# A change to a kernel

A Trainium2 kernel in raw Bass. Each change is traced through the code before it is run; then its result is given, and at the end why.

## The inputs

From the reference program:

~~~python
D_MODEL = 1024
BATCH = 1
SEQ = 512
DEPTH = 1
PLE_DIM = 256
M_HEADS = 4
M_HEAD_DIM = 128
M_WIDTH = M_HEADS * M_HEAD_DIM
M_CONV = 4
M_CHUNK = 64
DA_HEADS = 4
DA_HEAD_DIM = 64
DA_V_DIM = 2 * DA_HEAD_DIM
DA_QK_WIDTH = DA_HEADS * 2 * DA_HEAD_DIM
DA_WIDTH = DA_HEADS * DA_V_DIM
Q_BLOCK = 128
REL_BUCKETS = 32
REL_MAX_DIST = 128
D_FF = 2816
FFN_CONV = 3
N_BRANCHES = 2
EPS = 1e-6
NEG_BIG = -1e30
SPLITS = (M_WIDTH, M_WIDTH, M_WIDTH, M_WIDTH, M_HEADS, M_HEADS,
          DA_QK_WIDTH, DA_QK_WIDTH, DA_WIDTH, N_BRANCHES * D_MODEL)
IN_COLS = sum(SPLITS)
_first_inputs = first_inputs
DEPTH_2 = 2
N_MIXERS = 3
BLOCK = 128
NORM_EPS = 1e-6
SB_HEADS = 16
SB_HEAD_DIM = 64
SB_WIDTH = SB_HEADS * SB_HEAD_DIM
MLA_HEADS = 8
MLA_NOPE_DIM = 128
MLA_ROPE_DIM = 64
MLA_QK_DIM = MLA_NOPE_DIM + MLA_ROPE_DIM
MLA_V_DIM = 128
MLA_Q_RANK = 256
MLA_KV_RANK = 128
MLA_WIDTH = MLA_HEADS * MLA_V_DIM
ROPE_THETA = 10000.0
SWA_HEADS = 16
SWA_KV_HEADS = 4
SWA_HEAD_DIM = 64
H_A = 8
def setup_inputs(seed=0):
    out = dict(first_inputs(seed))
    for name, value in second_inputs(seed + 1).items():
        if name != "x":
            out[name + "_2"] = value
    for name, value in third_inputs(seed + 2).items():
        if name != "x":
            out[name + "_3"] = value
    return out
def setup_inputs(seed=0):
    import zlib
    import numpy as np
    out = dict(_drawn_inputs(seed))
    spreads = {}
    factors = {'m_conv_b': 7.518,
     'norm_ple_g': 8.0,
     'l0_norm_2': 8.0,
     'l1_norm_2': 8.0,
     'l1_q_a_norm_2': 8.0,
     'l1_kv_a_norm_2': 8.0,
     'l1_q_head_norm_2': 8.0,
     'l1_k_head_norm_2': 8.0,
     'norm_post_g_3': 23.424,
     'b_ada_3': 8.0,
     'norm_pre_g_3': 8.0,
     'sgu_ln_g_3': 6.527,
     'sgu_ln_b_3': 6.444,
     'sgu_b_3': 6.519,
     'fox_b_f_3': 3.939,
     'gnorm_a_g_3': 5.737,
     'gnorm_b_g_3': 5.94}
    for name, (base, spread) in spreads.items():
        noise = np.random.default_rng([zlib.crc32(name.encode()), seed]).standard_normal(out[name].shape)
        drawn = base * np.exp(spread * noise) if base else spread * noise
        out[name] = __import__('jax').numpy.asarray(drawn.astype(out[name].dtype))
    for name, factor in factors.items():
        out[name] = (out[name] * factor).astype(out[name].dtype)
    return out
~~~

## The kernel

This version passes the check below. Parts that the changes do not touch are left out, as marked.

~~~python
from contextlib import ExitStack
import numpy as np
import concourse.bass as bass
from concourse import mybir
F32 = mybir.dt.float32
F32R = mybir.dt.float32r
ALU = mybir.AluOpType
ACT = mybir.ActivationFunctionType
AX = mybir.AxisListType
P = 128
S = 512
D = 1024
DT = D // P
NQ = S // P
PANEL = 2048
D_FF = 2816
FT = D_FF // P
CH = FT // 2
M_HEADS, M_W, M_CONV = 4, 512, 4
DA_HEADS, DA_W, DA_D = 4, 512, 64
LAM_INIT = 0.2
REL_BUCKETS, REL_MAX_DIST = 32, 128
SB_HEADS, SB_D = 16, 64
SB_PAIRS = SB_HEADS // 2
MLA_HEADS, MLA_ROPE = 8, 64
MLA_QK = 128 + MLA_ROPE
Q_RANK, KV_RANK = 256, 128
FOX_HEADS, FOX_D = 8, 64
EPS = 1e-6
NEG = -1e30
NREL = P + S
BLK = [S - P * i for i in range(NQ)]
OFF = [0, 512, 896, 1152]
ZOFF = [0, 512, 1024, 896]
STRIPS = sum(BLK)
NADA = 36
PCOLS = dict(
# ... lines 38 to 41 left out
CCOLS = dict(ident=128, ones=128, tri=128, nots=128, neg=128, causal=128, trig=512)
NCONR = 640
def offsets(cols):
    at, out = 0, {}
    for name, n in cols.items():
        out[name] = at
        at += n
    return out, at
POFF, NPAR = offsets(PCOLS)
COFF, NCON = offsets(CCOLS)
G_IF, G_VM, G_OG, G_MQK = 0, 1, 3, 5
G_VD, G_DQK = 9, 11
G_MERGE, G_OUT1, G_FFN1 = 15, 27, 31
G_PLE = G_FFN1 + 3 * CH
G_PGATE = G_PLE + 1
G_SBV = G_PGATE + 4
G_SBG, G_SBQK, G_OUT2 = G_SBV + 4, G_SBV + 8, G_SBV + 16
G_LAT = G_OUT2 + 4
G_MLG, G_MLV, G_MLH, G_OUT3 = G_LAT + 2, G_LAT + 6, G_LAT + 7, G_LAT + 15
G_FFN2 = G_OUT3 + 4
G_U = G_FFN2 + 3 * CH
G_VG, G_FV, G_FF, G_FQK, G_OUT4 = G_U + 2, G_U + 4, G_U + 6, G_U + 7, G_U + 11
G_FFN3 = G_OUT4 + 4
NPANEL = G_FFN3 + 3 * CH
ARENA_N = 17472
def build(nc, x_in, p_in, par_in, con_in, hot_in, rows_in, sguw_in, w_in, ada_in, rel_tmp, out, stage):
    with ExitStack() as ctx:
        def sb(name, shape, dt=F32):
            return ctx.enter_context(nc.sbuf_tensor(name, shape, dt))
        sems = {}
        def sem(name):
            if name not in sems:
                sems[name] = ctx.enter_context(nc.semaphore(name))
            return sems[name]
        X = sb("X", [P, DT, S])
        HH = sb("HH", [P, DT, S], F32R)
        HL = sb("HL", [P, DT, S], F32R)
        YH = sb("YH", [P, DT, S], F32R)
        YL = sb("YL", [P, DT, S], F32R)
        WT = [sb(f"WT{i}", [P, PANEL]) for i in range(2)]
        WH = [sb(f"WH{i}", [P, PANEL], F32R) for i in range(2)]
        WL = [sb(f"WL{i}", [P, PANEL], F32R) for i in range(2)]
        PAR = sb("PAR", [P, NPAR])
        CON = sb("CON", [P, NCON])
        CONR = sb("CONR", [P, NCONR], F32R)
        LBH = sb("LBH", [P, STRIPS], F32R)
        LBL = sb("LBL", [P, STRIPS], F32R)
        MOD = sb("MOD", [P, 72])
        COLS = sb("COLS", [P, 64])
        ARENA = sb("ARENA", [P, ARENA_N])
        PS = ctx.enter_context(nc.psum_tensor("PS", [P, 8, S], F32))
        PSF = PS[:, :, :].rearrange("p b n -> p (b n)")
        def par(name, i=0, rows=slice(0, P)):
            return PAR[rows, bass.ds(POFF[name] + i, 1)]
        def con(name):
            return CON[:, COFF[name]:COFF[name] + CCOLS[name]]
        IDENT, ONES, CAUSAL, NEGM = (con(n) for n in ("ident", "ones", "causal", "neg"))
        IDENT_R, ONES_R, TRI_R, NOTS_R, NEGM_R = (CONR[:, COFF[n]:COFF[n] + P] for n in ("ident", "ones", "tri", "nots", "neg"))
        def pick(h, k):
            return CON[0:k, COFF["ident"] + h:COFF["ident"] + h + 1].to_broadcast([k, P])
        class Carve:
            def __init__(self, at=0):
                self.at = at
            def __call__(self, n):
                piece = ARENA[:, self.at:self.at + n]
                self.at += n
                assert self.at <= ARENA_N, self.at
                return piece
            def tiles(self, k, n=S):
                return self(k * n).rearrange("p (k n) -> p k n", k=k)
        a = Carve(ARENA_N - 9 * S)
        NT, NRS = a.tiles(8), a(S)
        a = Carve()
        VM, OG, QB, KB = a.tiles(NQ, M_W), a.tiles(4), a.tiles(2), a.tiles(2)
        AMB, ARG, CQ, HB = a(STRIPS), a(STRIPS), a.tiles(2), a.tiles(2)
        SQB, EGB, RSB, TB = a(S), a(S), a(S), a(S)
        LROW = [a(S) for _ in range(6)]
        a = Carve()
        VD, BT, QB_, KB_ = a.tiles(NQ, DA_W), a.tiles(4), a.tiles(2), a.tiles(2)
        SS, AJ, AT, HB_ = a.tiles(4), a.tiles(2), a.tiles(2), a.tiles(2)
        SQB_, RSB_, TB_, HOT = a(S), a(S), a(S), a(2 * NREL)
        a = Carve()
        GS, MIX, MT = a.tiles(4), a.tiles(8), a.tiles(2)
        a = Carve()
        CV, GE, GT = a.tiles(4), a.tiles(2), a.tiles(2)
        ada_at = a.at
        ADA = [a(2048) for _ in range(3)]
        PIN = a.tiles(2)
        ACC = ARENA[:, ada_at:ada_at + DT * S].rearrange("p (k n) -> p k n", k=DT)
        a = Carve()
        PPR, PSG = a.tiles(8), a.tiles(2)
        a = Carve()
        SV, SG, SQ_, SK_ = a.tiles(NQ, D), a.tiles(8), a.tiles(2), a.tiles(2)
        AZ, LB, ST = [a(STRIPS) for _ in range(2)], [a(STRIPS) for _ in range(2)], a(S)
        a = Carve()
        LV, LG, SQR = a.tiles(NQ, D), a.tiles(8), a.tiles(4)
        RAW = QKT0 = a.tiles(4)
        QKT = [QKT0, a.tiles(4)]
        RK, KBASE = a(S), a(S)
        PB, PT = a.tiles(2), a.tiles(2)
        RQ = PB[:, 0, :]
        a = Carve()
        GSQ = ARENA[:, 0:8 * S].rearrange("p (k n) -> p k n", k=8)
        UG, VGT, FV = a.tiles(4), a.tiles(NQ, 512), a.tiles(NQ, 512)
        LNB, SGW, SGB = a.tiles(2), a(1024).rearrange("p (h i) -> p h i", h=8), a(512).rearrange("p (q i) -> p q i", q=4)
        YA, YB = a.tiles(4), a.tiles(4)
        FQ, FK = a.tiles(2), a.tiles(2)
        PB_, PT_ = a.tiles(2), a.tiles(2)
        NCUM = a(S)
        STAT = a(64)
        n_panels = [G_MERGE, G_PLE, G_SBV, G_LAT, G_FFN2, NPANEL][stage]
        block = ctx.enter_context(nc.Block())
        def psb(b, rows=slice(0, P)):
            return PS[rows, b, :]
# ... lines 156 to 161 left out
            def panel(g, s):
                sp.wait_ge(sem("w_lo"), g - 1)
                sp.dma_start(WT[s][:, :], w_in[bass.ds(g, 1)].rearrange("a p n -> (a p) n")).then_inc(sem(f"w_dma{s}"), 16)
# ... lines 165 to 177 left out
            def store():
                sp.wait_ge(sem("x_final"), 1)
                sp.dma_start(out, X[:, :, :]).then_inc(sem("out_dma"), 16)
                sp.wait_ge(sem("out_dma"), 16)
            def ada(aidx, s, first=False):
                if not first:
                    sp.wait_ge(sem("ada_used"), aidx - 2)
                sp.dma_start(ADA[s], ada_in[bass.ds(aidx, 1)].rearrange("a p n -> (a p) n")).then_inc(sem(f"ada_dma{s}"), 16)
# ... lines 186 to 207 left out
        def _(pool):
            def low(g, s):
                pool.wait_ge(sem("w_hi"), g + 1)
                nc.gpsimd.tensor_tensor(WL[s][:, :], WT[s][:, :], WH[s][:, :].bitcast(F32),
                                        ALU.subtract).then_inc(sem("w_lo"), 1)
            last = n_panels
            with pool.Fori(0, last // 2) as i:
                low(2 * i, 0)
                low(2 * i + 1, 1)
            if last % 2:
                low(last - 1, 0)
        @block.tensor
        def _(pe):
            n = dict(phase=0, sq=0, h=0, pending=False)
            tiles = [0]
            def end_phase():
                n["phase"] += 1
                pe.drain().then_inc(sem("phase_end"), 1)
                pe.wait_ge(sem("phase_end"), 3 * n["phase"])
            def open_panel(g):
                pe.wait_ge(sem("w_lo"), g + 1)
                return g
            def take():
                t = tiles[0]
                tiles[0] += 1
                b = t % 2
                if t >= 2:
                    pe.wait_ge(sem(f"a_free{b}"), t // 2)
                return b
            def exact3(o, w, r, first, last):
                i0 = nc.tensor.matmul(o, w[0], r[0], start=first, stop=False, skip_group_check=True)
                nc.tensor.matmul(o, w[0], r[1], start=False, stop=False, skip_group_check=True)
                i2 = nc.tensor.matmul(o, w[1], r[0], start=False, stop=last, skip_group_check=True)
                return i0, i2
            def wtile(s, kt, ncol, k, c0, c1, base=0):
                w = lambda t: t[s][:, base + k * ncol + c0:base + k * ncol + c1]
                return w(WH), w(WL)
            def used(g, i0):
                if not (isinstance(g, int) and g == 0):
                    i0.then_inc(sem("w_used"), 1)
            def feature_tiles(g, s, kt, ncol, rh, rl, cols, base=0, first_of_panel=True, bank=None, done="a_done"):
                for j, c in enumerate(cols):
                    b = take() if bank is None else bank(j)
                    for k in range(kt):
                        if kt == DT:
                            h_tile(k)
                        i0, i2 = exact3(psb(b), wtile(s, kt, ncol, k, c, c + P, base), (rh(k), rl(k)), k == 0, k == kt - 1)
                        if first_of_panel and j == 0 and k == 0:
                            used(g, i0)
                    i2.then_inc(sem(done), 1)
# ... lines 258 to 273 left out
            def square(k):
                pe.wait_ge(sem("sq_ready"), n["sq"] + k + 1)
                i = nc.tensor.matmul(psb(3), ONES, NT[:, k, :], start=k == 0, stop=k == DT - 1, skip_group_check=True)
                if k == DT - 1:
                    i.then_inc(sem("ms_ready"), 1)
                    n["sq"] += DT
            def norm(first=0, ready=True):
                for k in range(first, DT):
                    square(k)
                if ready:
                    n["pending"] = True
            def h_tile(k):
                if n["pending"]:
                    pe.wait_ge(sem("h_ready"), n["h"] + k + 1)
                    if k == DT - 1:
                        n["pending"] = False
                        n["h"] += DT
            def panel_h(g):
                open_panel(g)
                feature_tiles(g, g % 2, 8, 256, h_hi, h_lo, (0, P))
            def v_panel(g):
                open_panel(g)
                token_tiles(g, g % 2, 8, 256, 256, (HH, HL))
            def out_gemm(g0, ready=True):
                for g in range(g0, g0 + 4):
                    open_panel(g)
                    feature_tiles(g, g % 2, 8, 256, y_hi, y_lo, (0, P))
                    if g > g0:
                        square(2 * (g - g0) - 2)
                        square(2 * (g - g0) - 1)
                norm(first=6, ready=ready)
# ... lines 305 to 440 left out
                def down(c, s, last=False):
                    g = g0 + 3 * c + 4 - (2 if last else 0)
                    open_panel(g)
                    pe.wait_ge(sem("g_ready"), down0 + c + 1)
                    for j in range(8):
                        b = 4 + j % 4
                        pe.wait_ge(sem("b_read"), b0 + 8 * c + j + 1)
                        for k in range(2):
                            i0, i2 = exact3(psb(b), wtile(s, 2, D, k, P * j, P * j + P), (YH[:, k, :], YL[:, k, :]), k == 0, k == 1)
                            if j == 0 and k == 0:
                                used(g, i0)
                        i2.then_inc(sem("b_done"), 1)
                def ada(aidx0, step=0):
                    for q in range(3):
                        s = q
                        pe.wait_ge(sem(f"ada_dma{s}"), 16 * (aidx0 // 3 + 1) if isinstance(aidx0, int) else 16 * step + 16)
                        for col in range(2):
                            for k in range(8):
                                m = nc.tensor.matmul(PS[:, 2, bass.ds(2 * (aidx0 + q) + col, 1)], ADA[s][:, 256 * k + P * col:256 * k + P * col + P],
                                                     COLS[:, 8 + k:9 + k], start=k == 0, stop=k == 7, skip_group_check=True)
                        m.then_inc(sem("ada_used"), 1)
# ... lines 462 to 500 left out
            for p in range(SB_PAIRS):
# ... lines 502 to 504 left out
                for i in (0, 1, 3, 2):
                    for e in range(2):
                        b0, r = 2 + 3 * e, slice(64 * e, 64 * e + 64)
                        z = PSF[:, S * b0 + ZOFF[i]:S * b0 + ZOFF[i] + BLK[i]]
                        nc.tensor.matmul(z, SK_[r, p % 2, P * i:P * (i + 1)], SQ_[r, p % 2, P * i:S], start=i != 3, stop=False,
                                         skip_group_check=True)
                for e in range(2):
                    for i in range(NQ):
                        o = S * (2 + 3 * e) + ZOFF[i]
                        m = nc.tensor.matmul(PSF[:, o:o + P], IDENT_R, NOTS_R, start=False, stop=False, skip_group_check=True)
                    m.then_inc(sem("z_ready"), 1)
                if p < SB_PAIRS - 1:
                    panel_h(G_SBQK + p + 1)
                for e in range(2):
# ... lines 519 to 521 left out
                    for i in range(NQ):
                        for j in range(i, NQ):
                            o = S * b0 + ZOFF[i] + P * (j - i)
                            for part in (LBH, LBL):
                                m = nc.tensor.matmul(PSF[:, o:o + BLK[j]], TRI_R if j == i else ONES_R, part[:, ZOFF[j]:ZOFF[j] + BLK[j]],
                                                     start=False, stop=j == NQ - 1 and part is LBL, skip_group_check=True)
                    m.then_inc(sem("sf_ready"), 1)
                pe.wait_ge(sem("sa_ready"), 2 * p + 2)
                for i in range(NQ):
                    for e in range(2):
                        w = 2 * p + e
                        m = nc.tensor.matmul(PS[64 * e:64 * e + 64, 2 + 3 * e, P * i:S], SV[:, i, 64 * w:64 * w + 64],
                                             AZ[e][:, ZOFF[i]:ZOFF[i] + BLK[i]], start=i == 0, stop=i == NQ - 1, skip_group_check=True)
                        if i == NQ - 1:
                            m.then_inc(sem("so_ready"), 1)
# ... lines 537 to 609 left out
            for h in range(MLA_HEADS):
                pe.wait_ge(sem("mlqk_ready"), h + 1)
                QK = QKT[h % 2]
                def score(j, o):
                    q, k = slice(P * j, P * (j + 1)), slice(0, P * (j + 1))
                    nc.tensor.matmul(o, QK[:, 0, q], QK[:, 2, k], start=True, stop=False, skip_group_check=True)
                    nc.tensor.matmul(o, QK[:, 1, q], QK[:, 3, k], start=False, stop=False, skip_group_check=True)
                    return nc.tensor.matmul(o[:, P * j:P * (j + 1)], IDENT, NEGM, start=False, stop=True, skip_group_check=True)
                def out_free():
                    if h >= 2:
                        pe.wait_ge(sem("mlo_read"), h - 1)
# ... lines 621 to 654 left out
                    def score(j, o):
                        r = slice(64 * e, 64 * e + 64)
                        nc.tensor.matmul(o, FQ[r, p % 2, P * j:P * (j + 1)], FK[r, p % 2, 0:P * (j + 1)], start=True, stop=False,
                                         skip_group_check=True)
                        nc.tensor.matmul(o, pick(w, 8), NCUM[0:8, 0:P * (j + 1)], start=False, stop=False, skip_group_check=True)
                        return nc.tensor.matmul(o[:, P * j:P * (j + 1)], IDENT, NEGM, start=False, stop=True, skip_group_check=True)
                    def out_free():
                        if p >= 2:
                            pe.wait_ge(sem("fo_read"), p - 1)
# ... lines 664 to 679 left out
        def _(act):
            n = dict(phase=0, nt=0, ms=0, att=0, x=0)
            tiles = [0]
            def end_phase():
                n["phase"] += 1
                act.drain().then_inc(sem("phase_end"), 1)
                act.wait_ge(sem("phase_end"), 3 * n["phase"])
            def f(o, i, fn, **kw):
                return nc.scalar.activation(o, i, fn, **kw)
            def high(g, s):
                act.wait_ge(sem(f"w_dma{s}"), 16 * (g // 2 + 1))
                if g >= 2:
                    act.wait_ge(sem("w_used"), g - 1)
                nc.scalar.copy(WH[s][:, :], WT[s][:, :]).then_inc(sem("w_hi"), 1)
            def next_panel(g):
                if g + 1 < n_panels:
                    high(g + 1, (g + 1) % 2)
            def take():
                t = tiles[0]
                tiles[0] += 1
                act.wait_ge(sem("a_done"), t + 1)
                return t % 2
            def skip(k):
                tiles[0] += k
            def free(i, b):
                i.then_inc(sem(f"a_free{b}"), 1)
            def squares(src, k0=0, k1=DT):
                for k in range(k0, k1):
                    if n["ms"]:
                        act.wait_ge(sem("x_new"), n["x"] + k + 1)
                    else:
                        act.wait_ge(sem(f"x_dma{k // 2}"), 16)
                    f(NT[:, k, :], src[:, k, :], ACT.Square).then_inc(sem("sq_ready"), 1)
# ... lines 713 to 728 left out
            def out_gemm(g0, src=X, **kw):
                for q in range(4):
                    next_panel(g0 + q)
                    skip(2)
                    if q:
                        squares(src, 2 * q - 2, 2 * q)
                norm(src, first=6, **kw)
            def v_panel(g, dst, c0):
                next_panel(g)
                for q in range(2):
                    b = take()
                    free(nc.scalar.copy(dst[:, 2 * q:2 * q + 2, c0:c0 + 256], PS[:, b, :].rearrange("p (t n) -> p t n", t=2)), b)
            def gate_panel(g, dst, fn):
                next_panel(g)
                for q in range(2):
                    b = take()
                    free(f(dst[q], psb(b), fn), b)
# ... lines 746 to 764 left out
            def silus(h):
                for q, dst in ((0, QB), (1, KB)):
                    act.wait_ge(sem("mcv_ready"), 2 * h + q + 1)
                    f(dst[:, h % 2, :], CQ[:, q, :], ACT.Silu).then_inc(sem("mqk_ready"), 1)
            def m_root():
                act.wait_ge(sem("mms"), n.setdefault("mms", 0) + 1)
                n["mms"] += 1
                f(RSB, psb(7), ACT.Sqrt, scale=1.0 / P, bias=par("eps")).then_inc(sem("mrs_ready"), 1)
# ... lines 773 to 799 left out
            def qk_copy(g, Q, K, w, name, scale=1.0):
                next_panel(g)
                for dst, sc in ((Q, scale), (K, 1.0)):
                    b = take()
                    f(dst[:, w % 2, :], psb(b), ACT.Copy, scale=sc).then_inc(sem(f"a_free{b}"), 1)
                act.drain().then_inc(sem(name), 2)
            def d_root():
                act.wait_ge(sem("dms"), n.setdefault("dms", 0) + 1)
                n["dms"] += 1
                c = (1.0 - LAM_INIT) ** 2
                f(RSB_, psb(7), ACT.Sqrt, scale=1.0 / (P * c), bias=par("eps_da")).then_inc(sem("drs_ready"), 1)
            def at_copy(v, j):
                act.wait_ge(sem("tr_ready"), v + 1)
                nc.scalar.copy(AT[:, j % 2, 0:P * (j + 1)], PS[:, 4 + j % 2, 0:P * (j + 1)]).then_inc(sem("at_ready"), 1)
# ... lines 814 to 850 left out
                def mid(c):
                    for q in range(2):
                        if conv:
                            act.wait_ge(sem("cv_ready"), v0 + 2 * c + q + 1)
                            f(GE[:, q, :], CV[:, 2 + q, :], ACT.Gelu_apprx_tanh).then_inc(sem("ge_ready"), 1)
                        else:
                            act.wait_ge(sem("a_done"), t0 + 4 * c + q + 1)
                            b = (t0 + q) % 2
                            free(f(GE[:, q, :], psb(b), ACT.Silu), b)
                def hi(k, gk):
                    s = gk % 2
                    act.wait_ge(sem(f"w_dma{s}"), w_base(k, gk))
                    act.wait_ge(sem("w_used"), k - 1)
                    nc.scalar.copy(WH[s][:, :], WT[s][:, :]).then_inc(sem("w_hi"), 1)
                def w_base(k, gk):
                    return 16 * (gk // 2 + 1) + (k - gk) * 8
                high(g0 + 1, (g0 + 1) % 2)
                if not conv:
                    mid(0)
                    high(g0 + 2, g0 % 2)
                else:
                    high(g0 + 2, g0 % 2)
                    mid(0)
                with act.Fori(0, (CH - 1) // 2) as i:
                    for h in range(2):
                        c = 2 * i + h
                        g = g0 + 2 + 3 * h
                        hi(g + 1 + 6 * i, g + 1)
                        if not conv:
                            mid(c + 1)
                            hi(g + 2 + 6 * i, g + 2)
                        else:
                            hi(g + 2 + 6 * i, g + 2)
                            mid(c + 1)
                        hi(g + 3 + 6 * i, g + 3)
                next_panel(g0 + 3 * CH - 1)
                tiles[0] = t0 + 4 * CH
                n["ge"] = e0 + 2 * CH
                if conv:
                    n["cv"] = v0 + 2 * CH
            f(COLS[:, 8:16], PAR[:, POFF["c"]:POFF["c"] + 8], ACT.Silu).then_inc(sem("c_ready"), 1)
            ffn(G_FFN1, True)
            if stage == 1:
                return
            next_panel(G_PLE)
            for j in range(8):
                b = take()
                free(nc.scalar.copy(PPR[:, j, :], psb(b)), b)
            norm()
            for q in range(4):
                next_panel(G_PGATE + q)
                for e in range(2):
                    k = 2 * q + e
                    b = take()
                    if k >= 2:
                        act.wait_ge(sem("pg_used"), k - 1)
                    f(PSG[:, e, :], psb(b), ACT.Sigmoid).then_inc(sem(f"a_free{b}"), 1)
                    act.drain().then_inc(sem("pg_ready"), 1)
                if q:
                    squares(X, 2 * q - 2, 2 * q)
            norm(first=6, split=False)
            if stage == 2:
                return
            norm()
            for q in range(4):
                v_panel(G_SBV + q, SV, 256 * q)
            for q in range(4):
                gate_panel(G_SBG + q, [SG[:, 2 * q, :], SG[:, 2 * q + 1, :]], ACT.Silu)
            qk_copy(G_SBQK, SQ_, SK_, 0, "sqk_ready", scale=SB_D ** -0.5)
            for p in range(SB_PAIRS):
                for e in range(2):
                    act.wait_ge(sem("saz_ready"), 2 * p + e + 1)
                    f(AZ[e], AZ[e], ACT.Exp, scale=-1.0)
                    act.drain()
                    f(AZ[e], AZ[e], ACT.Ln, bias=1.0).then_inc(sem("sln_ready"), 1)
                if p < SB_PAIRS - 1:
                    qk_copy(G_SBQK + p + 1, SQ_, SK_, p + 1, "sqk_ready", scale=SB_D ** -0.5)
                for e in range(2):
                    act.wait_ge(sem("sf_ready"), 2 * p + e + 1)
                    b0 = 2 + 3 * e
                    f(AZ[e], PSF[:, S * b0:S * b0 + STRIPS], ACT.Exp).then_inc(sem("sa_ready"), 1)
            end_phase()
            out_gemm(G_OUT2)
            if stage == 3:
                return
            def attention(w, pb, pt, scale, meanwhile=None):
                for step in range(NQ + 2):
                    if step == 2 and meanwhile:
                        meanwhile()
                    if step < NQ:
                        v = n["att"] + NQ * w + step
                        act.wait_ge(sem("nm_ready"), v + 1)
                        if NQ * w + step >= 2:
                            act.wait_ge(sem("ptr_ready"), v - 1)
                        f(pb[:, step % 2, 0:P * (step + 1)], PS[:, 2 + step % 2, 0:P * (step + 1)], ACT.Exp, scale=scale(step),
                          bias=COLS[:, 16 + step:17 + step], accum_out=COLS[:, step:step + 1]).then_inc(sem("pe_exp"), 1)
                    if step >= 2:
                        j = step - 2
                        act.wait_ge(sem("ptr_ready"), n["att"] + NQ * w + j + 1)
                        nc.scalar.copy(pt[:, j % 2, 0:P * (j + 1)], PS[:, 4 + j % 2, 0:P * (j + 1)]).then_inc(sem("pt_ready"), 1)
            for q in range(2):
                next_panel(G_LAT + q)
                for e in range(2):
                    b = take()
                    k = 2 * q + e
                    f(SQR[:, k, :], psb(b), ACT.Square)
                    free(nc.scalar.copy(RAW[:, k, :] if k < 3 else KBASE, psb(b)), b)
            act.drain().then_inc(sem("lsq_ready"), 1)
            for q in range(4):
                gate_panel(G_MLG + q, [LG[:, 2 * q, :], LG[:, 2 * q + 1, :]], ACT.Silu)
            b = take()
            free(f(RQ, psb(b), ACT.Sqrt, scale=1.0 / Q_RANK, bias=par("eps")), b)
            b = take()
            free(f(RK, psb(b), ACT.Sqrt, scale=1.0 / KV_RANK, bias=par("eps")), b)
            act.drain().then_inc(sem("lroot_ready"), 1)
            next_panel(G_MLV)
            for t in range(NQ):
                for c in range(2):
                    b = take()
                    free(nc.scalar.copy(LV[:, t, S * c:S * (c + 1)], psb(b)), b)
            def mla_head(h):
                next_panel(G_MLH + h)
                if h == 0:
                    act.wait_ge(sem("lat_ready"), 1)
                for k in range(3):
                    b = take()
                    i = f(SQR[:, k, :], psb(b), ACT.Square)
                    i.then_inc(sem("hsq_ready"), 1)
                    if k != 1:
                        free(f(QKT[h % 2][:, k, :], psb(b), ACT.Copy, scale=par("qn_g" if k == 0 else "kn_g")), b)
                b = take()
                free(f(RK, psb(b), ACT.Sqrt, scale=1.0 / MLA_QK, bias=par("eps")), b)
                b = take()
                free(f(COLS[:, 48 + 4 * (h % 2):52 + 4 * (h % 2)], PS[:, b, 0:4], ACT.Sqrt, scale=1.0 / MLA_QK, bias=par("eps")), b)
                act.drain().then_inc(sem("hroot_ready"), 1)
            mla_head(0)
            for h in range(MLA_HEADS):
                attention(h, PB, PT, lambda j: COLS[:, 56 + 4 * (h % 2) + j:57 + 4 * (h % 2) + j],
                          (lambda: mla_head(h + 1)) if h < MLA_HEADS - 1 else None)
            n["att"] = NQ * MLA_HEADS
            end_phase()
            out_gemm(G_OUT3, shift=(lambda k: MOD[:, k:k + 1]) if stage == 5 else None)
            if stage == 4:
                return
# ... lines 995 to 1039 left out
        def _(dve):
            n = dict(phase=0, root=0, hh=0, att=0)
            tiles = [0]
            ts, tt, stt = nc.vector.tensor_scalar, nc.vector.tensor_tensor, nc.vector.scalar_tensor_tensor
            def end_phase():
                n["phase"] += 1
                dve.drain().then_inc(sem("phase_end"), 1)
                dve.wait_ge(sem("phase_end"), 3 * n["phase"])
            def take():
                t = tiles[0]
                tiles[0] += 1
                dve.wait_ge(sem("a_done"), t + 1)
                return t % 2
            def skip(k):
                tiles[0] += k
            def free(i, b):
                i.then_inc(sem(f"a_free{b}"), 1)
            def root():
                n["root"] += 1
                dve.wait_ge(sem("root_ready"), n["root"])
                nc.vector.reciprocal(NRS, NRS)
                dve.drain()
            def norm(gain, shift=None):
                root()
                for k in range(DT + 1):
                    if k < DT:
                        stt(out=NT[:, k, :], in0=X[:, k, :], scalar=gain(k), in1=NRS, op0=ALU.mult, op1=ALU.mult).then_inc(sem("nt_ready"), 1)
                    if k:
                        dve.wait_ge(sem("hh_ready"), n["hh"] + k)
                        hh = HH[:, k - 1, :].bitcast(F32)
                        if shift is None:
                            i = tt(HL[:, k - 1, :], NT[:, k - 1, :], hh, ALU.subtract)
                        else:
                            i = stt(out=HL[:, k - 1, :], in0=NT[:, k - 1, :], scalar=shift(k - 1), in1=hh, op0=ALU.add, op1=ALU.subtract)
                        i.then_inc(sem("h_ready"), 1)
                n["hh"] += DT
            def new():
                dve.drain().then_inc(sem("x_new"), 1)
            def split(src, k, done=None):
                nc.vector.tensor_copy(YH[:, k, :], src)
                dve.drain()
                i = tt(YL[:, k, :], src, YH[:, k, :].bitcast(F32), ALU.subtract)
                if done:
                    i.then_inc(sem(done), 1)
            def add_out(dst, first=False):
                for k in range(8):
                    b = take()
                    if first:
                        free(nc.vector.tensor_copy(dst[:, k, :], psb(b)), b)
                    else:
                        free(tt(dst[:, k, :], psb(b), dst[:, k, :], ALU.add), b)
                    new()
            def conv(dst, b, taps, bias, w):
                ts(dst, psb(b), w(taps - 1), bias, ALU.mult, ALU.add)
                for d in range(1, taps):
                    dve.drain()
                    i = stt(out=dst[:, d:S], in0=PS[:, b, 0:S - d], scalar=w(taps - 1 - d), in1=dst[:, d:S], op0=ALU.mult, op1=ALU.add)
                return i
            def log_sigmoid_begin(z, az, name):
                stt(out=az, in0=z, scalar=-1.0, in1=z, op0=ALU.mult, op1=ALU.max).then_inc(sem(name), 1)
            dve.wait_ge(sem("in_dma"), 32)
            nc.vector.tensor_copy(CONR[:, :], CON[:, 0:NCONR]).then_inc(sem("conr_ready"), 1)
# ... lines 1102 to 1113 left out
            dve.drain()
            tt(z, z, az, ALU.subtract)
            dve.drain()
            cum, u, nm, negm = LROW[4][0:4, :], LROW[1][0:4, :], LROW[2][0:4, :], LROW[3][0:4, :]
            nc.vector.tensor_tensor_scan(cum, negm, z, 0.0, ALU.mult, ALU.add)
            dve.drain()
            tt(u, li, cum, ALU.subtract).then_inc(sem("u_ready"), 1)
            dve.drain()
            nc.vector.memset(z, 0.0)
# ... lines 1123 to 1126 left out
            dve.drain()
            tt(negm, nm, cum, ALU.subtract)
            dve.drain().then_inc(sem("u_ready"), 1)
            skip(4 + 4)
            def m_conv(h):
                for q in range(2):
                    b = take()
                    k = 4 * q + h
                    if h:
                        dve.wait_ge(sem("mqk_ready"), 2 * (h - 1) + q + 1)
                    i = conv(CQ[:, q, :], b, M_CONV, par("conv_b", k), lambda j: par("conv_w", 8 * j + k))
                    free(i, b)
                    dve.drain().then_inc(sem("mcv_ready"), 1)
            def m_finish(h):
                dve.wait_ge(sem("mrs_ready"), h + 1)
                nc.vector.reciprocal(RSB, RSB)
                dve.drain()
                stt(out=TB, in0=HB[:, h % 2, :], scalar=par("m_norm", h), in1=RSB, op0=ALU.mult, op1=ALU.mult)
                dve.drain()
                tt(TB, TB, OG[:, h, :], ALU.mult)
                dve.drain()
                split(TB, h)
                dve.drain().then_inc(sem("mfin"), 1)
            m_conv(0)
            dve.wait_ge(sem("ucol_ready"), 1)
            for h in range(M_HEADS):
# ... lines 1153 to 1156 left out
                for i in range(NQ):
# ... lines 1158 to 1161 left out
                    dve.drain()
                    stt(out=AMB[:, o:o + BLK[i]], in0=PS[:, 3 + i % 2, 0:BLK[i]], scalar=float(P) ** -0.5, in1=ARG[:, o:o + BLK[i]],
                        op0=ALU.mult, op1=ALU.mult).then_inc(sem("am_ready"), 1)
                if h < M_HEADS - 1:
# ... lines 1166 to 1169 left out
                dve.wait_ge(sem("eg_ready"), h + 1)
                stt(out=EGB, in0=psb(6), scalar=-1.0, in1=EGB, op0=ALU.mult, op1=ALU.max)
                dve.drain()
                tt(EGB, psb(6), EGB, ALU.max)
# ... lines 1174 to 1190 left out
            dve.wait_ge(sem("lame_ready"), 1)
            tt(COLS[:, 24:25], COLS[:, 26:27], COLS[:, 25:26], ALU.subtract)
            dve.drain()
            ts(COLS[:, 24:25], COLS[:, 24:25], -LAM_INIT, None, ALU.add)
            skip(4 + 8)
            dve.wait_ge(sem("bt_dma"), 16)
            def d_finish(h):
                dve.wait_ge(sem("drs_ready"), h + 1)
                nc.vector.reciprocal(RSB_, RSB_)
                dve.drain()
                stt(out=TB_, in0=HB_[:, h % 2, :], scalar=par("da_norm", h), in1=RSB_, op0=ALU.mult, op1=ALU.mult)
                dve.drain()
                split(TB_, 4 + h)
                dve.drain()
            for h in range(DA_HEADS):
                for step in range(NQ + 1):
                    if step < NQ:
                        j = step
                        w = P * (j + 1)
                        for c in range(2):
                            u = 8 * h + 2 * j + c
                            dve.wait_ge(sem("ds_ready"), u + 1)
                            bias = BT[:, h, P * j + 127::-1]
                            stt(out=SS[:, u % 4, 0:w], in0=PS[:, 2 + c, 0:w], scalar=DA_D ** -0.5, in1=bias,
                                op0=ALU.mult, op1=ALU.add).then_inc(sem("ss_done"), 1)
                            dve.drain()
# ... lines 1217 to 1219 left out
                    if step:
# ... lines 1221 to 1233 left out
                        dve.drain()
                        stt(out=AJ[:, j % 2, 0:w], in0=SS[:, (u + 1) % 4, 0:w], scalar=r1, in1=AJ[:, j % 2, 0:w],
                            op0=ALU.mult, op1=ALU.add).then_inc(sem("aj_ready"), 1)
                if h:
# ... lines 1238 to 1263 left out
            for k in range(8):
                i = tt(YL[:, k, :], MIX[:, k, :], YH[:, k, :].bitcast(F32), ALU.subtract)
            i.then_inc(sem("mix_ready"), 1)
            end_phase()
            add_out(X)
            def ffn(gain, shift, conv_on, dst):
# ... lines 1270 to 1291 left out
                def product(c):
                    if conv_on:
                        for q in range(2):
                            dve.wait_ge(sem("ge_ready"), e0 + 2 * c + q + 1)
                            tt(GT[:, q, :], CV[:, q, :], GE[:, q, :], ALU.mult)
                    dve.drain()
                    for q in range(2):
                        nc.vector.tensor_copy(YH[:, q, :], GT[:, q, :])
                    dve.drain()
                    for q in range(2):
                        i = tt(YL[:, q, :], GT[:, q, :], YH[:, q, :].bitcast(F32), ALU.subtract)
                    i.then_inc(sem("g_ready"), 1)
                def down(c, last=False):
                    for j in range(8):
                        dve.wait_ge(sem("b_done"), 8 * (down0 + c) + j + 1)
                        tt(dst[:, j, :], psb(4 + j % 4), dst[:, j, :], ALU.add).then_inc(sem("b_read"), 1)
                        if last:
                            new()
                up(0)
                product(0)
                with dve.Fori(0, (CH - 1) // 2) as i:
                    for h in range(2):
                        c = 2 * i + h
                        up(c + 1)
                        down(c)
                        product(c + 1)
                if conv_on:
                    dve.wait_ge(sem("p_dma"), 16)
                    for k in range(2):
                        nc.vector.tensor_copy(YH[:, 2 + k, :], PIN[:, k, :])
                    dve.drain()
                    for k in range(2):
                        i = tt(YL[:, 2 + k, :], PIN[:, k, :], YH[:, 2 + k, :].bitcast(F32), ALU.subtract)
                    i.then_inc(sem("p_ready"), 1)
                down(CH - 1, last=True)
                tiles[0] = t0 + 4 * CH
                n["down"] = down0 + CH
            ffn(lambda k: par("norm_ffn", k), None, True, X)
            dve.wait_ge(sem("ada_used"), NADA)
            tt(MOD[:, :], PS[:, 2, 0:72], PAR[:, POFF["b_ada"]:POFF["b_ada"] + 72], ALU.add)
            dve.drain()
            for s in range(3):
                sc, gt = MOD[:, 24 * s + 8:24 * s + 16], MOD[:, 24 * s + 16:24 * s + 24]
                stt(out=sc, in0=sc, scalar=1.0, in1=PAR[:, POFF["pre"] + 8 * s:POFF["pre"] + 8 * s + 8], op0=ALU.add, op1=ALU.mult)
                stt(out=gt, in0=gt, scalar=1.0, in1=PAR[:, POFF["post"] + 8 * s:POFF["post"] + 8 * s + 8], op0=ALU.add, op1=ALU.mult)
            dve.drain()
            for s in (0, 2):
                gt = MOD[:, 24 * s + 16:24 * s + 24]
                ts(gt, gt, 0.5, None, ALU.mult)
            if stage == 1:
                dve.drain().then_inc(sem("x_final"), 1)
                return
            norm(lambda k: par("norm_ple", k))
            skip(8 + 8)
            for k in range(8):
                dve.wait_ge(sem("pg_ready"), k + 1)
                tt(PSG[:, k % 2, :], PSG[:, k % 2, :], PPR[:, k, :], ALU.mult)
                dve.drain()
                tt(X[:, k, :], X[:, k, :], PSG[:, k % 2, :], ALU.add).then_inc(sem("pg_used"), 1)
                new()
            root()
            for k in range(DT):
                stt(out=X[:, k, :], in0=X[:, k, :], scalar=par("norm_final", k), in1=NRS, op0=ALU.mult, op1=ALU.mult)
                new()
            if stage == 2:
                dve.drain().then_inc(sem("x_final"), 1)
                return
            norm(lambda k: par("l0_norm", k))
            skip(8 + 8 + 2 * SB_PAIRS)
            for p in range(SB_PAIRS):
                for e in range(2):
                    w = 2 * p + e
                    b0 = 2 + 3 * e
                    zp = PSF[:, S * b0:S * b0 + STRIPS]
                    dve.wait_ge(sem("z_ready"), w + 1)
                    ts(LB[e], zp, -1.0, 0.0, ALU.mult, ALU.min)
                    dve.drain()
                    stt(out=AZ[e], in0=LB[e], scalar=-2.0, in1=zp, op0=ALU.mult, op1=ALU.subtract).then_inc(sem("saz_ready"), 1)
                for e in range(2):
                    w = 2 * p + e
                    dve.wait_ge(sem("sln_ready"), w + 1)
                    dve.drain()
                    tt(LB[e], LB[e], AZ[e], ALU.subtract)
                    if w:
                        dve.wait_ge(sem("sf_ready"), w)
                    dve.drain()
                    nc.vector.tensor_copy(LBH[:, :], LB[e])
                    dve.drain()
                    tt(LBL[:, :], LB[e], LBH[:, :].bitcast(F32), ALU.subtract).then_inc(sem("sl_ready"), 1)
                for e in range(2):
                    w = 2 * p + e
                    r = slice(64 * e, 64 * e + 64)
                    dve.wait_ge(sem("so_ready"), w + 1)
                    tt(ST[r, :], PS[r, 2 + 3 * e, :], SG[r, p, :], ALU.mult).then_inc(sem("so_read"), 1)
                dve.drain()
                split(ST, p, "sy_ready")
                dve.drain()
            end_phase()
            add_out(X)
            if stage == 3:
                dve.drain().then_inc(sem("x_final"), 1)
                return
            def attention(w, pb, scale, meanwhile=None):
                for step in range(NQ + 1):
                    if step == 2 and meanwhile:
                        meanwhile()
                    if step < NQ:
                        v = n["att"] + NQ * w + step
                        dve.wait_ge(sem("s_ready"), v + 1)
                        nc.vector.tensor_reduce(COLS[:, 20 + step:21 + step], PS[:, 2 + step % 2, 0:P * (step + 1)], AX.X, ALU.max)
                        dve.drain()
                        ts(COLS[:, 16 + step:17 + step], COLS[:, 20 + step:21 + step], scale(step), -1.0, ALU.mult, ALU.mult)\
                            .then_inc(sem("nm_ready"), 1)
                    if step:
                        j = step - 1
                        v = n["att"] + NQ * w + j
                        dve.wait_ge(sem("pe_exp"), v + 1)
                        nc.vector.reciprocal(COLS[:, 4 + j:5 + j], COLS[:, j:j + 1])
                        dve.drain()
                        ts(pb[:, j % 2, 0:P * (j + 1)], pb[:, j % 2, 0:P * (j + 1)], COLS[:, 4 + j:5 + j], None, ALU.mult).then_inc(sem("pn_ready"), 1)
            norm(lambda k: par("l1_norm", k))
            skip(4 + 8 + 2 + 8)
            dve.wait_ge(sem("a_done"), tiles[0] - 10)
            dve.wait_ge(sem("lroot_ready"), 1)
            nc.vector.reciprocal(RQ, RQ)
            nc.vector.reciprocal(RK, RK)
            dve.drain()
            for k in range(3):
                g = par("q_a", k) if k < 2 else par("kv_a")
                stt(out=RAW[:, k, :], in0=RAW[:, k, :], scalar=g, in1=RQ if k < 2 else RK, op0=ALU.mult, op1=ALU.mult)
            dve.drain()
            for k in range(3):
                nc.vector.tensor_copy(HH[:, k, :], RAW[:, k, :])
            dve.drain()
            for k in range(3):
                i = tt(HL[:, k, :], RAW[:, k, :], HH[:, k, :].bitcast(F32), ALU.subtract)
            TRIG = con("trig")
            stt(out=KBASE, in0=KBASE, scalar=par("kr_g"), in1=TRIG, op0=ALU.mult, op1=ALU.mult)
            dve.drain()
            up, dn = slice(0, 64), slice(64, P)
            nc.vector.tensor_copy(QKT[1][up, 0, :], KBASE[dn, :])
            nc.vector.tensor_copy(QKT[1][dn, 0, :], KBASE[up, :])
            dve.drain()
            tt(KBASE, KBASE, QKT[1][:, 0, :], ALU.add)
            dve.drain().then_inc(sem("lat_ready"), 1)
            def mla_head(h):
                QK = QKT[h % 2]
                skip(1)
                b = take()
                dve.wait_ge(sem("hsq_ready"), 3 * h + 2)
                free(stt(out=QK[:, 1, :], in0=psb(b), scalar=par("qr_g"), in1=TRIG, op0=ALU.mult, op1=ALU.mult), b)
                skip(3)
                dve.wait_ge(sem("hroot_ready"), h + 1)
# ... lines 1445 to 1467 left out
            def mod(s, kind):
                return lambda k: MOD[:, 24 * s + 8 * kind + k:24 * s + 8 * kind + k + 1]
            def post(s):
                root()
                for k in range(DT + 1):
                    if k < DT:
                        stt(out=NT[:, k, :], in0=ACC[:, k, :], scalar=mod(s, 2)(k), in1=NRS, op0=ALU.mult, op1=ALU.mult)
                    if k:
                        tt(X[:, k - 1, :], X[:, k - 1, :], NT[:, k - 1, :], ALU.add)
                    new() if k else dve.drain()
# ... lines 1478 to 1502 left out
            dve.drain()
            tt(z, z, NCUM[0:8, :], ALU.subtract)
            dve.drain()
            nc.vector.tensor_tensor_scan(NCUM[0:8, :], YB[0:8, 0, :], z, 0.0, ALU.mult, ALU.add)
# ... lines 1507 to 1512 left out
            for t in range(NQ):
                ts(VGT[:, t, :], VGT[:, t, :], STAT[:, 24 + 2 * t:25 + 2 * t], STAT[:, 44 + t:45 + t], ALU.subtract, ALU.mult)
            dve.drain()
            for t in range(NQ):
# ... lines 1517 to 1540 left out
            for q, (src, g) in enumerate(((YA, "gn_a"), (YB, "gn_b"))):
                for k in range(4):
                    stt(out=src[:, k, :], in0=src[:, k, :], scalar=par(g, k), in1=FQ[:, q, :], op0=ALU.mult, op1=ALU.mult)
            dve.drain()
            for k in range(8):
                nc.vector.tensor_copy(YH[:, k, :], (YA if k < 4 else YB)[:, k % 4, :])
            dve.drain()
            for k in range(8):
                i = tt(YL[:, k, :], (YA if k < 4 else YB)[:, k % 4, :], YH[:, k, :].bitcast(F32), ALU.subtract)
            dve.drain().then_inc(sem("gy_ready"), 1)
            end_phase()
# ... lines 1552 to 1557 left out
def pack(w, groups):
    kt = w.shape[0] // P
    out = np.zeros((len(groups), P, PANEL), np.float32)
    for n, cols in enumerate(groups):
        sub = np.zeros((kt, P, len(cols)), np.float32)
        keep = cols >= 0
        sub[:, :, keep] = w[:, cols[keep]].reshape(kt, P, -1)
        out[n, :, :kt * len(cols)] = sub.transpose(1, 0, 2).reshape(P, -1)
    return out
def cols(*spans):
    return np.concatenate([np.arange(a, b) if a >= 0 else np.full(b, -1) for a, b in spans])
def runs(start, width, count, step=None):
    return [cols((start + i * (step or width), start + i * (step or width) + width)) for i in range(count)]
def ffn_panels(first, down, chunks):
    out = [first[0], first[1]]
    for c in range(chunks - 1):
        out += [first[2 * c + 2], first[2 * c + 3], down[c]]
    return out + [down[chunks - 1]]
# ... lines 1576 to 1589 left out
    def rows2(wd):
        return [pack(wd[256 * c:256 * c + 256], runs(0, D, 1))[0] for c in range(CH)]
# ... lines 1592 to 1611 left out
    def swiglu(k):
        wg, wu = (pack(a[name][0, k], runs(0, 256, CH)) for name in ("ffn_w_gate_3", "ffn_w_up_3"))
        first = [x for c in range(CH) for x in (wg[c], wu[c])]
        return ffn_panels(first, rows2(a["ffn_w_down_3"][0, k]), CH)
# ... lines 1616 to 1626 left out
    def put(name, v):
        v = np.asarray(v).reshape(-1, P).T
        t[:, POFF[name]:POFF[name] + v.shape[1]] = v
# ... lines 1630 to 1670 left out
def broadcast_rows(a):
    t = np.zeros((P, 1536), np.float32)
    t[:, 0:512] = a["sgu_ln_g_3"]
    t[:, 512:1024] = a["sgu_ln_b_3"]
    b = a["sgu_b_3"][0].reshape(4, 2, P)
    t[0:64, 1024:] = b[:, 0].reshape(1, 512)
    t[64:128, 1024:] = b[:, 1].reshape(1, 512)
    return t
STAGE = 5
def kernel(**inputs):
# ... lines 1681 to 1697 left out
    args = [nc.dram_tensor(k, v.shape, mybir.dt.from_np(v.dtype), kind="ExternalInput").ap() for k, v in arrays.items()]
    rel_tmp = nc.dram_tensor("rel_rows", (DA_HEADS, NREL), F32).ap()
    out = nc.dram_tensor("out_fm", (P, DT, S), F32, kind="ExternalOutput").ap()
# ... lines 1701 to 1704 left out
~~~

## The check

Each version is built for the chip and then run in the instruction-level simulator with its race detector on. The run must end, and the outputs must be finite and agree with the reference within bounds. A version can fail by a data race, a semaphore race, a deadlock, NaN or inf, wrong values, a read of memory that it has not written, or a refusal by the build. The simulator fills memory that was never written with NaN and refuses most reads of bytes that still belong to an earlier tile.

## Change 1, to the kernel above

~~~diff
--- before.py
+++ after.py
@@ -919,9 +919,13 @@
             qk_copy(G_SBQK, SQ_, SK_, 0, "sqk_ready", scale=SB_D ** -0.5)
             for p in range(SB_PAIRS):
                 for e in range(2):
-                    act.wait_ge(sem("saz_ready"), 2 * p + e + 1)
+                    act.wait_ge(sem("z_ready"), 2 * p + e + 1)
+                    f(AZ[e], PSF[:, S * (2 + 3 * e):S * (2 + 3 * e) + STRIPS], ACT.Abs)
+                act.drain()
+                for e in range(2):
                     f(AZ[e], AZ[e], ACT.Exp, scale=-1.0)
-                    act.drain()
+                act.drain()
+                for e in range(2):
                     f(AZ[e], AZ[e], ACT.Ln, bias=1.0).then_inc(sem("sln_ready"), 1)
                 if p < SB_PAIRS - 1:
                     qk_copy(G_SBQK + p + 1, SQ_, SK_, p + 1, "sqk_ready", scale=SB_D ** -0.5)
@@ -1365,8 +1369,6 @@
                     zp = PSF[:, S * b0:S * b0 + STRIPS]
                     dve.wait_ge(sem("z_ready"), w + 1)
                     ts(LB[e], zp, -1.0, 0.0, ALU.mult, ALU.min)
-                    dve.drain()
-                    stt(out=AZ[e], in0=LB[e], scalar=-2.0, in1=zp, op0=ALU.mult, op1=ALU.subtract).then_inc(sem("saz_ready"), 1)
                 for e in range(2):
                     w = 2 * p + e
                     dve.wait_ge(sem("sln_ready"), w + 1)
~~~

### Trace

1. Hunk 1 (ACT, stick-breaking loop):
   - the wait on `saz_ready` becomes a wait on `z_ready` at the same count, 2p+e+1.
   - a new `ACT.Abs` reads `PSF[:, S*(2+3e) : +STRIPS]` into `AZ[e]`.
   - Exp and Ln become two loops over e with a drain between them. `sln_ready` is still incremented once per e.

   Hunk 2 (DVE): the drain and the `stt` that wrote `AZ[e]` and incremented `saz_ready` are removed. `ts(LB[e], zp, -1.0, 0.0, mult, min)` stays.

2. Values. The old code gives LB = min(-z, 0) and AZ = -2·LB - z. For z=3, LB=-3 and AZ=3. For z=-3, LB=0 and AZ=3. AZ is |z|, the same as Abs. Exp(-|z|) and Ln(1+·) are unchanged, so the arithmetic holds.

3. Semaphore counts. PE increments `z_ready` once per e: 1, 2 at p=0, 7, 8 at p=3, 15, 16 at p=7. ACT waits for 1, 2, then 7, 8, then 15, 16, and DVE waits for the same values. Two waiters on a monotone count consume nothing. No printed wait on `saz_ready` remains. `sln_ready` reaches 2p+2 per trip, as DVE's w+1 requires.

4. Cycle? ACT needs `z_ready`, which PE raises before `panel_h`. ACT reaches `qk_copy(G_SBQK+p+1)` after both Ln instructions, and neither Ln needs DVE. PE in `panel_h` waits for bank 0 or 1, which ACT frees in the `qk_copy` of the panel before, without depending on that wait's successors. Lines 502-504 and 519-521 are left out; the printed order adds no cycle.

5. Is AZ overwritten too early? At p=1, Abs writes `AZ[0]` after `z_ready` ≥ 3. PE read AZ in the value matmuls of p=0, which it issued before the scores of p=1; the Trainium skill's TensorE page says matmuls complete in program order. DVE read `AZ[e]` before `sl_ready`, ahead of the suffix sums and `sa_ready`. The overwrite is ordered. At p=0, AZ occupies arena columns 10240 to 12800, below NT at 12864, so the pending norm tiles are untouched.

6. Same-engine hazards on ACT. Abs for e=0 and e=1, drain, Exp twice, drain, Ln twice: each in-place read follows a drain. The later Exp into `AZ[e]` waits on `sf_ready`, which depends through DVE on `sln_ready`. On DVE, `LB[e]` is written, then the next loop waits and drains before `tt(LB[e], LB[e], AZ[e])`. The removed drain is covered.

7. Do PE's suffix sums write z before Abs has read it? They follow `sl_ready`, as far as the printed increment shows, and DVE reaches that only after `sln_ready`, which follows the drained Abs. This write is ordered against both readers.

8. Operands: Abs reads fp32 PSUM and writes fp32 SBUF, 1280 columns, legal for ACT. The range spans banks 2, 3 and half of 4 for e=0, and 5, 6 and half of 7 for e=1, the same span the later Exp reads.

9. What orders the two readers of z? At p=0, `z_ready` reaches 1. ACT starts `f(AZ[0], PSF[:, 1024:2304], ACT.Abs)` and DVE starts `ts(LB[0], zp, ...)` over the same columns, all 128 partitions. Neither engine waits on the other here. At `z_ready`=2 both turn to columns 2560:3840. Trips 3 and 7 repeat this at counts 7/8 and 15/16. Formerly ACT never touched z at this point: it waited for `saz_ready` and worked in SBUF only.

10. Do two reads matter? The Trainium skill's PSUM page states that ScalarE and VectorE accessing one bank and quadrant at once raises `PSUM_COLLISION`, reads against reads included, and that readers mostly get wrong data. Both streams begin in bank 2 on the same release and sweep the same banks. In `mla_head`, by contrast, DVE waits for `hsq_ready` 3h+2, incremented by ACT's Square on that bank, before reading it; that wait also protects the bank's release, so it does not alone prove how the checker treats reads.

11. Weighing: values, counts, drains, AZ reuse and the later matmul writes all close. The unordered ACT and DVE reads of banks 2-4 and 5-7 stay open from the first pair. The forecast is a PSUM bank conflict at p=0, with residual doubt over whether the detector reports two readers.

Verdict before the run: it fails with a data race (chance of passing: 30 in 100).

### Result

The version failed with a data race.

~~~text
PsumBankConflict: PSUM bank conflict (core 0): Activation READ(PS) and the earlier DVE READ(PS) both use PSUM bank 2, partitions 0-31, and nothing orders them: the earlier instruction is DVE instruction #759 and engine Activation is only synchronized with DVE instructions through #758.
Prior Instruction I-12558 : DVE TensorScalarPtr wait:S[z_ready]>=1 out=[dt.float32@ARENA_set+12800:[[17472, 128], [1, 1280]]] in=[dt.float32@PS_set+1024:[[4096, 128], [1, 1280]], -1, 0] op0=AluOpType.mult reverse0=False op1=AluOpType.min reverse1=False apply_transpose=False is_tensor_scalar_addr=False is_scalar_tensor_tensor=False is_tensor_tensor_scan=False negate_second_output=False 
Current Instruction I-9980 : ACT Activation wait:S[z_ready]>=1 out=[dt.float32@ARENA_set+10240:[[17472, 128], [1, 1280]]] in=[dt.float32@PS_set+1024:[[4096, 128], [1, 1280]], 0, 1, 0] func=ActivationFunctionType.Abs 
~~~

## Trying a fix

Steps 9 and 10 found it: at `z_ready` 1, DVE #759, `ts(LB[0], zp, ...)`, and the ACT Abs both read bank 2, and ACT is synchronised only through #758. The repair here orders Abs after `ts`; incrementing `saz_ready` on `ts` does so for each e.

~~~diff
--- before.py
+++ after.py
@@ -920,5 +920,5 @@
             for p in range(SB_PAIRS):
                 for e in range(2):
-                    act.wait_ge(sem("z_ready"), 2 * p + e + 1)
+                    act.wait_ge(sem("saz_ready"), 2 * p + e + 1)
                     f(AZ[e], PSF[:, S * (2 + 3 * e):S * (2 + 3 * e) + STRIPS], ACT.Abs)
                 act.drain()
@@ -1369,5 +1369,5 @@
                     zp = PSF[:, S * b0:S * b0 + STRIPS]
                     dve.wait_ge(sem("z_ready"), w + 1)
-                    ts(LB[e], zp, -1.0, 0.0, ALU.mult, ALU.min)
+                    ts(LB[e], zp, -1.0, 0.0, ALU.mult, ALU.min).then_inc(sem("saz_ready"), 1)
                 for e in range(2):
                     w = 2 * p + e
~~~

Each Abs now follows the DVE read of the same banks, and through it the score matmuls behind `z_ready`. The counts 2p+e+1 match one increment per e. While ACT reads banks 2-4, DVE may read 5-7, which are disjoint. No cycle arises, since `ts` does not need ACT's result. The remaining risk is an access in a left-out line or in back-to-back `sln_ready` increments, which is small. Chance of passing: 93 in 100.

The patched version passed the check.

The run confirms that the DVE read before the Abs clears the check and that no second fault was behind it; the patched version was not run on a chip. The patch cures the fault, since `saz_ready` rises when the `ts` completes. It gives up only the overlap of the two reads of one z; the Abs, the grouped Exp and Ln and the removed `stt` stay. The two edited lines were tested only together.

## Why change 1 failed

The rule is on the Trainium skill's PSUM page: ScalarE and VectorE may not be in one bank and quadrant at once, reads against reads included.

The kernel before the change kept ACT off z here. ACT waited for `saz_ready`, raised by the `stt` after DVE's drained `ts`, and then worked on `AZ[e]` in SBUF.

A chip would be harmed when the reads overlap: the page reports `PSUM_COLLISION`, status 1004, and mostly wrong data for colliding readers. This kernel on a chip: not run.

The trace in hindsight. Step 9 decided it, and step 10 supplied the rule that two readers also collide. Both hold.

Recounted: STRIPS 1280, AZ 10240 to 12800, NT from 12864, e=1 columns 2560 to 3840, and `z_ready` counts 1/2, 7/8, 15/16.

The result settles the doubt in step 11 over whether the detector reports two readers: it does. Steps 4 and 7 leaned in part on omitted PE lines. The patched version keeps the new Abs, the new drains and the removal of the `stt`, and it passed, so the simulator accepts the parts that those steps closed. In the patched version ACT stands behind PE through DVE's wait for `z_ready`.

To carry over. When a change moves work to another engine so that it reads PSUM directly, list every other engine's reads and writes of the same bank and quadrant, and find a wait, or a chain of waits, that orders each pair; a shared wait on the producer orders neither reader against the other.
